# A change to a kernel

A Trainium2 kernel in raw Bass. Each change is traced through the code before it is run; then its result is given, and at the end why.

## The inputs

From the reference program:

~~~python
D_MODEL = 1024
BATCH = 1
SEQ = 512
DEPTH = 2
HEAD_DIM = 64
H_A = 8
KV_RANK = 128
H_IDX = 8
D_IDX = 64
TOPK_MAX = 256
H_B = 8
Q_BLOCK = 128
N_BUCKETS = 32
T5_MAX_DIST = 128
G_C = 8
CHUNK = 128
C_WIDTH = G_C * HEAD_DIM
G_D = 8
D_WIDTH = G_D * HEAD_DIM
CONV_W = 3
D_FF = 2816
N_EVEN = (DEPTH + 1) // 2
N_ODD = DEPTH // 2
ALPHA = (2.0 * DEPTH) ** 0.25
BETA = (8.0 * DEPTH) ** -0.25
LN_EPS = 1e-5
EVEN_WIDTHS = (H_A * HEAD_DIM, KV_RANK, H_IDX * D_IDX, D_IDX, H_IDX,
               H_B * HEAD_DIM, H_B * HEAD_DIM, H_B * HEAD_DIM, H_B)
ODD_WIDTHS = (C_WIDTH, C_WIDTH, D_WIDTH, D_WIDTH, D_WIDTH)
EVEN_PROJ = sum(EVEN_WIDTHS)
ODD_PROJ = sum(ODD_WIDTHS)
EVEN_MIX = H_A * HEAD_DIM + H_B * HEAD_DIM
ODD_MIX = C_WIDTH + D_WIDTH
DEPTH_2 = 1
CTX_LEN = 256
GRID_W = 64
ATT_HEADS = 8
ATT_KV_HEADS = 2
ATT_GROUP = ATT_HEADS // ATT_KV_HEADS
ATT_HEAD_DIM = 64
ATT_WIDTH = ATT_HEADS * ATT_HEAD_DIM
ATT_KV_WIDTH = ATT_KV_HEADS * ATT_HEAD_DIM
ROPE_THETA = 10000.0
def setup_inputs(seed=0):
    out = dict(first_inputs(seed))
    for name, value in second_inputs(seed + 1).items():
        if name != "x":
            out[name + "_2"] = value
    return out
def setup_inputs(seed=0):
    import zlib
    import numpy as np
    out = dict(_drawn_inputs(seed))
    spreads = {}
    factors = {'rel_bias': 3.224,
     'od_sgu_g': 8.0,
     'od_sgu_b': 3.558,
     'ctx_2': 6.271,
     'c_ctx_2': 2.825,
     'b_mod_2': 2.71,
     'g_norm1_2': 8.0,
     'g_q_2': 8.0,
     'g_k_2': 8.0,
     'lb_raw_2': 8.0,
     'g_hg_2': 8.0,
     'g_norm2_2': 8.0,
     'g_final_2': 2.732}
    for name, (base, spread) in spreads.items():
        noise = np.random.default_rng([zlib.crc32(name.encode()), seed]).standard_normal(out[name].shape)
        drawn = base * np.exp(spread * noise) if base else spread * noise
        out[name] = __import__('jax').numpy.asarray(drawn.astype(out[name].dtype))
    for name, factor in factors.items():
        out[name] = (out[name] * factor).astype(out[name].dtype)
    return out
~~~

## The kernel

This version passes the check below. Parts that the changes do not touch are left out, as marked.

~~~python
import math
from contextlib import ExitStack
import concourse.bass as bass
import numpy as np
from concourse import mybir
F32 = mybir.dt.float32
F32R = mybir.dt.float32r
U8 = mybir.dt.uint8
ALU = mybir.AluOpType
ACT = mybir.ActivationFunctionType
AX = mybir.AxisListType
P = 128
D = 1024
KD = D // P
# ... lines 15 to 17 left out
HEADS, HD = 8, 64
D_IDX = 64
# ... lines 20 to 43 left out
        self.before, self.next = before, None
        self.loaded, self.high, self.low, self.used = signals
# ... lines 46 to 55 left out
def build(nc, A, out):
    with ExitStack() as ctx:
# ... lines 58 to 60 left out
        def sb(name, shape, dt=F32, at=None):
# ... lines 62 to 68 left out
        def keep(name, shape, dt=F32):
# ... lines 70 to 79 left out
        ident = keep("ident", [P, P])
        mean_of = keep("mean_of", [P, P])
# ... lines 82 to 86 left out
        psum = ctx.enter_context(nc.psum_tensor("psum", [P, 8 * T], F32))
        bank = [psum[:, b * T:(b + 1) * T] for b in range(8)]
        signals = ([sem(f"w_loaded{s}") for s in range(RAW)], sem("w_high"), sem("w_low"), sem("w_used"))
        W, before = {}, None
# ... lines 91 to 99 left out
        def prefetch(sp, w):
            for s in range(RAW):
                if w.before:
                    sp.wait_ge(w.low, w.before.c0 + max(range(s, w.before.n, RAW)) + 1)
                load_chunk(sp, w, s, s)
        def stream_in(sp, w):
            full = w.n // RAW
            with sp.Fori(1, full) as i:
                for s in range(RAW):
                    sp.wait_ge(w.low, i * RAW + (w.c0 + s - RAW + 1))
                    load_chunk(sp, w, s, i * RAW + s)
            for c in range(full * RAW, w.n):
                sp.wait_ge(w.low, w.c0 + c - RAW + 1)
# ... lines 113 to 121 left out
        def split_low(dve, w, i, j):
            s = j % RAW
            dve.wait_ge(w.high, i * RAW + (w.c0 + j + 1))
            nc.vector.tensor_tensor(w_lo[:, s % SPLIT, 0:w.cols], raw[:, s, 0:w.cols],
                                    w_hi[:, s % SPLIT, 0:w.cols].bitcast(F32), ALU.subtract).then_inc(w.low, 1)
# ... lines 127 to 149 left out
        def products(pe, w, slot, right, acc, k0=0, first=True, last=True):
# ... lines 151 to 161 left out
        class Stage(Part):
# ... lines 163 to 183 left out
            def chunk(self, pe, i, j):
# ... lines 185 to 189 left out
                pe.wait_ge(w.low, i * RAW + (w.c0 + j + 1))
                products(pe, w, j, self.right, bank[b][:, :], k0=part * w.kt, first=part == 0, last=part == self.per - 1)\
                    .then_inc(w.used, 1)
            def first_chunks(self, pe):
                w, lag = self.w, KD // 2
                for k in range(w.kt + lag):
                    if k < w.kt:
                        pe.wait_ge(x_ready, self.x_base + k + 1)
                    for j, kj in ((0, k), (1, k - lag)):
                        if kj == 0:
                            pe.wait_ge(acc_free[j], self.free_at(0, j))
                            pe.wait_ge(w.low, w.c0 + j + 1)
# ... lines 202 to 226 left out
            def low(self, dve, i, j, ahead):
                if ahead:
                    split_low(dve, self.w, i, j + SPLIT)
                elif self.follow:
                    split_low(dve, self.follow.w, 0, i * RAW + j + SPLIT - self.w.n)
# ... lines 232 to 245 left out
        at = ARENA
        hT, at = sb("ev_hT", [P, EV_N, T], at=at)
        near, at = sb("near_bias", [P, HEADS, 2 * P], at=at)
        far, at = sb("far_bias", [P, HEADS], at=at)
        ATT = at
        relb, at = sb("relb", [N_BUCKETS, HEADS], at=at)
        relrep, at = sb("relrep", [N_BUCKETS, HEADS, P], at=at)
        onehot, at = sb("onehot", [N_BUCKETS, SKEW], at=at)
        brow, at = sb("brow", [P, HEADS, SKEW], at=at)
# ... lines 255 to 263 left out
        with nc.Block() as block:
# ... lines 265 to 281 left out
            def _(act):
                for b in range(2):
                    act.sem_inc(acc_free[b], 1)
                act.dma_start(ident[:, :], A["ident"]).then_inc(s_par, 16)
                act.dma_start(mean_of[:, :], A["mean_of"]).then_inc(s_par, 16)
# ... lines 287 to 337 left out
        at = ATT
        w_uk, at = sb("w_uk", [P, 4, P], at=at)
        w_uv, at = sb("w_uv", [P, HEADS, HD], at=at)
        c_tm, at = sb("c_tm", [P, NB, P], at=at)
        v_tm, at = sb("v_tm", [P, NB, HEADS * HD], at=at)
        wtm, at = sb("wtm", [P, NB, HEADS], at=at)
        fq8, at = sb("fq8", [P, NB, HEADS], at=at)
        cumf, at = sb("cumf", [HEADS, T], at=at)
        causal, at = sb("causal", [P, P], at=at)
        ncum8, at = sb("ncum8", [P, HEADS, T], at=at)
        score, at = sb("score", [P, T], at=at)
        pTa, at = sb("pTa", [P, NB, 4, P], at=at)
        pTb, at = sb("pTb", [P, 2, NB, P], at=at)
        Xa, at = sb("addend", [P, 3, T], at=at)
# ... lines 352 to 386 left out
        with nc.Block() as block:
# ... lines 388 to 393 left out
            def _(pool):
# ... lines 395 to 400 left out
                for i in range(NB):
                    w = (i + 1) * P
                    for k in range(UNITS):
# ... lines 404 to 407 left out
                        if k < HEADS:
                            nc.gpsimd.tensor_scalar(X[:, 0:w], ncum8[:, h, 0:w], 1.0, fq8[:, i, h:h + 1],
                                                    ALU.mult, ALU.add).then_inc(a["zero"], 1)
# ... lines 411 to 413 left out
                        else:
# ... lines 415 to 420 left out
                            nc.gpsimd.tensor_tensor(X[:, w - n:w], mneg[:, w - n:w], near[:, h, 2 * P - n:2 * P],
                                                    ALU.add).then_inc(a["addend"], 1)
# ... lines 423 to 428 left out
            def _(act):
                f = hT[0:HEADS, EV_MISC, :]
                cf = A["place"]["b_f"]
                nc.scalar.activation(lf[:, 0, :], f, ACT.Abs, bias=cols[0:HEADS, cf:cf + 1]).then_inc(a["lsig"], 1)
                act.wait_ge(a["lsig"], 1)
                nc.scalar.activation(lf[:, 1, :], lf[:, 0, :], ACT.Exp, scale=-1.0).then_inc(a["lsig"], 1)
                act.wait_ge(a["lsig"], 2)
                nc.scalar.activation(lf[:, 2, :], lf[:, 1, :], ACT.Ln, bias=1.0).then_inc(a["lsig"], 1)
                for h in range(HEADS):
                    act.wait_ge(a["spread"], h + 1)
                    nc.scalar.activation(ncum8[:, h, :], bank[h % 2][:, :], ACT.Copy, scale=-8.0).then_inc(a["spread_out"], 1)
                def b5_out(n, dst, scale=1.0):
                    act.wait_ge(a["b5"], n)
                    nc.scalar.activation(dst, bank[5][:, :].rearrange("p (h q) -> p h q", h=4), ACT.Copy,
                                         scale=scale).then_inc(a["b5_out"], 1)
# ... lines 444 to 462 left out
                for s in range(UNITS * NB + 8):
                    i, k = s // UNITS, s % UNITS
                    if i < NB:
# ... lines 466 to 469 left out
                        if k < HEADS and i + 1 < NB:
# ... lines 471 to 475 left out
                            nc.scalar.activation(rbuf[:, k % 2, 0:w], bank[job % 3][:, 0:w], ACT.Relu,
                                                 scale=float(D_IDX) ** -0.5).then_inc(a["relu"], 1)
# ... lines 478 to 493 left out
            def _(dve):
# ... lines 495 to 506 left out
                nc.vector.tensor_scalar(cumf[:, :], hT[0:HEADS, EV_MISC, :], cols[0:HEADS, cf:cf + 1], 0.0,
                                        ALU.add, ALU.min).then_inc(a["cumf"], 1)
# ... lines 509 to 535 left out
                def o_low(src, i, half, done, number, sig):
                    dve.wait_ge(done, number)
# ... lines 538 to 541 left out
                for s in range(UNITS * NB + 9):
                    i, k = s // UNITS, s % UNITS
                    v = s - 2
                    if 0 <= v < UNITS * NB:
                        dve.wait_ge(a["exp"], v + 1)
                        nc.vector.reciprocal(stat[:, 2, v:v + 1], stat[:, 1, v:v + 1]).then_inc(a["recip"], 1)
                    if i < NB:
                        w = (i + 1) * P
                        kind, _, h = job_of(i, k)
# ... lines 551 to 555 left out
                        nc.vector.tensor_tensor_reduce(
                            out=tl[:, s % RING, 0:w], in0=bank[job % 3][:, 0:w], in1=Xa[:, s % 3, 0:w],
                            scale=-1.0 if kind == "a" else -float(HD) ** -0.5, scalar=3.0e38, op0=ALU.add, op1=ALU.min,
# ... lines 559 to 581 left out
            def _(pe):
# ... lines 583 to 589 left out
                for h in range(HEADS):
                    if h >= 2:
                        pe.wait_ge(a["spread_out"], h - 1)
                    nc.tensor.matmul(bank[h % 2][:, :], ident[0:HEADS, h:h + 1].to_broadcast([HEADS, P]), cumf[:, :],
                                     start=True, stop=True).then_inc(a["spread"], 1)
# ... lines 595 to 617 left out
                def turn(i, k):
# ... lines 619 to 624 left out
                    for j in range(i + 1):
                        mm = nc.tensor.transpose(bank[3 + u % 2][:, blk(j)], tl[:, u % RING, blk(j)], ident[:, :])
# ... lines 627 to 681 left out
        hidH, at = sb("hidH", [P, NFF, T], F32R, at=HID)
        hidL, at = sb("hidL", [P, NFF, T], F32R, at=at)
        scratch = at - 9 * T * 4
        sq, at_s = sb("sq", [P, 2, T], at=scratch)
        stat_cols, at_s = sb("stat_cols", [P, 5, NB], at=at_s)
        yt, at_s = sb("y", [P, 3, T], at=at_s)
        ht, at_s = sb("h", [P, 3, T], at=at_s)
        zsum, at = sb("zsum", [P, T], at=at)
        ab, at = sb("gate_value", [P, 2, T], at=at)
        hid, at = sb("hid", [P, T], at=at)
# ... lines 692 to 694 left out
        csil, at = sb("c_silu", [P, D], at=MOD)
        cctx, at = sb("cctx_silu", [P, D], at=at)
        mod_raw, at = sb("mod_raw", [P, 2, D], at=at)
        mod_part, at = sb("mod_part", [P, RAW, 2], at=at)
        mod_product = psum[:, 2 * T:2 * T + D]
        mod_in = [sem(f"mod_in{s}") for s in range(2)]
        c_in, c_silu, mod_used, mod_kept, mod_evac = map(sem, ("c_in", "c_silu", "mod_used", "mod_kept", "mod_evac"))
        mod_tiles = modT[:, :, :].rearrange("p (i j) v -> p i j v", j=RAW)
        class Modulation:
# ... lines 704 to 730 left out
            def row_sums(self, s, silu, column):
                return nc.vector.tensor_tensor_reduce(out=mod_product, in0=mod_raw[:, s, :], in1=silu[:, :], scale=1.0, scalar=0.0,
                                                      op0=ALU.mult, op1=ALU.add, accum_out=column)
# ... lines 734 to 754 left out
            def finish(self, dve):
                bm = A["place"]["b_mod"]
                dve.wait_ge(mod_kept, self.loops + self.both // RAW + 1)
                for v, n in enumerate((mod_n, mod_ctx)):
                    nc.vector.tensor_tensor(modT[:, 0:n, v], modT[:, 0:n, v], cols[:, bm:bm + n], ALU.add).then_inc(mod_evac, 1)
                dve.wait_ge(mod_evac, 2)
                for n, (scale, v, g) in enumerate(((8, 0, "g1"), (32, 0, "g2"), (8, 1, "g1"))):
                    g0 = A["place"][g]
                    nc.vector.scalar_tensor_tensor(gmod[:, n, :], modT[:, scale:scale + KD, v], 1.0, cols[:, g0:g0 + KD],
                                                   ALU.add, ALU.mult).then_inc(mod_evac, 1)
        s_zsum = sem("z_summed")
        s_out = [sem(f"stored{s}") for s in range(3)]
        nm = {n: sem("norm_" + n) for n in ("off", "pre", "sq", "zsq", "mean", "small", "root", "spread", "sum", "y", "affine",
# ... lines 768 to 777 left out
        class Residual(Stage):
            def __init__(self, w, right, per, gate=None, hidden=None, x_base=None, mods=None):
                super().__init__(w, right, per, x_base)
                self.gate, self.hidden, self.mods = gate, hidden, mods
                ln = gate is None
                self.nt = RAW // per
                self.late = 3 - per
                self.c = {n: take(n, m) for n, m in (("zsum", KD * ln), ("mean", 1 * ln), ("root", 1 * ln), ("off", self.late * ln),
                                                     ("pre", (KD - self.late) * ln), ("sq", KD), ("zsq", KD))}
                if per == 2:
                    self.sums = {t: [t - 1] for t in range(1, KD)}
                else:
                    self.sums = {3: [0], 4: [1, 2], 5: [3, 4], 6: [5], 7: [6]}
# ... lines 791 to 798 left out
            def summed_before(self, i, t0):
                if not isinstance(i, int):
                    return [t0 - 1]
                return [t - i * self.nt for t in self.sums.get(i * self.nt + t0, [])]
# ... lines 803 to 809 left out
            def after_chunk(self, pe, j):
                if j == self.per and self.gate is None:
                    pe.wait_ge(acc_free[0], self.f0[0] + 2)
                    nc.tensor.matmul(bank[6][:, :], mean_of[:, :], xT[:, 0, :], start=True, stop=True).then_inc(nm["mean"], 1)
# ... lines 814 to 828 left out
            def last_low(self, dve):
                self.low(dve, 0, self.w.n - 1, False)
            def scalar(self, act):
                self.first_high(act)
                def chunk(i, j, ahead):
                    if j % self.per == self.per - 1:
                        t0 = j // self.per
                        if isinstance(i, int) and i * self.nt + t0 == self.late and self.gate is None:
                            act.wait_ge(nm["mean"], self.c["mean"] + 1)
                            nc.scalar.activation(bank[6][:, :], bank[6][:, :], ACT.Copy, scale=float(KD)).then_inc(nm["root"], 1)
# ... lines 839 to 846 left out
            def vector(self, dve):
# ... lines 848 to 858 left out
                def prepare(x):
                    dve.wait_ge(nm["root"], self.c["root"] + 1)
                    nc.vector.scalar_tensor_tensor(x, x, ALPHA, bank[6][:, :], ALU.mult, ALU.subtract).then_inc(nm["pre"], 1)
                def add_tile(i, r):
                    self.written(dve, i, r)
                    dve.wait_ge(s_zsum, i * nt + (self.c["zsum"] + r + 1))
                    nc.vector.tensor_tensor(zsum[:, :], zsum[:, :], xT[:, i * nt + r, :], ALU.add).then_inc(s_zsum, 1)
                def add_square(i, r):
                    dve.wait_ge(nm["sq"], i * nt + (self.c["sq"] + r + 1))
                    dve.wait_ge(nm["zsq"], i * nt + (self.c["zsq"] + r + 1))
                    nc.vector.tensor_tensor(zsq[:, :], zsq[:, :], tile_sq[:, r % 2, :], ALU.add).then_inc(nm["zsq"], 1)
                def chunk(i, j, ahead):
# ... lines 871 to 873 left out
                    if j % self.per == self.per - 1:
# ... lines 875 to 883 left out
                            if self.gate is None:
                                add_tile(i, r)
                            add_square(i, r)
                        self.finished(dve, i, j)
                        if shifted:
                            dve.wait_ge(nm["pre"], i * nt + (self.c["pre"] + t0 - self.late + 1))
                            ins = nc.vector.tensor_tensor(x, x, bank[b][:, :], ALU.add)
                        elif self.gate is None:
                            ins = nc.vector.scalar_tensor_tensor(x, x, ALPHA, bank[b][:, :], ALU.mult, ALU.add)
                        else:
                            ins = nc.vector.scalar_tensor_tensor(x, bank[b][:, :], modT[:, i * nt + (self.gate + t0), 0:1], x,
                                                                 ALU.mult, ALU.add)
                        self.emptied(ins, j)
                        if isinstance(i, int) and i * RAW + j == self.w.n - 1:
                            return
                    self.low(dve, i, j, ahead)
                self.after_tiles(dve, chunk)
        def keep_clock(pe, number):
            for _ in range(number):
                nc.tensor.matmul(bank[5][:, 0:P], mean_of[:, :], ident[:, :], start=True, stop=True)
        class Norm(Part):
            def __init__(self, kind, gain, shift, eps, right=None, ready=None, source=None, before=None):
# ... lines 906 to 913 stand in the diff
                self.zsum, self.zsq = count["zsum"], count["zsq"]
                self.ready = ready
            def at(self, name, t):
                return self.c[name] + t + 1
            def tensor(self, pe):
                def zeros(to, start):
                    return nc.tensor.matmul(to[:, 0:NB], mean_of[0:HD, :], ident[0:HD, HD:HD + NB], start=start, stop=not start)
                def column(to, source, stop):
                    for c in range(NB):
                        mm = nc.tensor.matmul(to[:, c:c + 1], source[:, blk(c)], mean_of[:, 0:1], start=False, stop=False)
                    return zeros(to, False) if stop else mm
                def spread(to, row):
                    for c in range(NB):
                        mm = nc.tensor.matmul(to[:, blk(c)], stat_cols[:, row, c:c + 1].to_broadcast([P, P]), ident[:, :],
                                              start=True, stop=True)
                    mm.then_inc(nm["spread"], 1)
                last = KD - 1
                zeros(self.squares, True)
                if self.kind == "ln":
                    zeros(self.sums, True)
                    pe.wait_ge(s_zsum, self.zsum)
# ... lines 935 to 940 stand in the diff
                        column(self.squares, sq[:, t % 2, :], t == last).then_inc(nm["sum"], 1)
                else:
                    pe.wait_ge(nm["zsq"], self.zsq)
                    column(self.squares, zsq, False)
                    pe.wait_ge(nm["sq"], self.before.c["sq"] + KD)
                    column(self.squares, tile_sq[:, last % 2, :], True).then_inc(nm["sum"], 1)
# ... lines 947 to 958 stand in the diff
                if self.source:
                    load_table(ACT.Sqrt)
                    for t in range(KD):
                        act.wait_ge(*self.source(t))
                        if t >= 2:
                            act.wait_ge(nm["sum"], self.at("sum", t - 2))
                        nc.scalar.activation(sq[:, t % 2, :], self.x[:, t, :], ACT.Square).then_inc(nm["sq"], 1)
                e = A["place"]["eps"] + self.eps
                if self.kind == "ln":
                    act.wait_ge(nm["small"], self.at("small", 2))
                    var = stat_cols[:, 1, :]
                else:
                    act.wait_ge(nm["sum"], self.at("sum", KD - 1 if self.source else 0))
                    var = self.squares[:, 0:NB]
                nc.scalar.activation(stat_cols[:, 3, :], var, ACT.Sqrt, bias=cols[:, e:e + 1]).then_inc(nm["root"], 1)
                if self.before:
                    self.before.last_high(act)
                if self.right:
                    for t in range(KD):
# ... lines 978 to 1014 stand in the diff
                        dve.wait_ge(nm["high"], self.at("high", t))
# ... lines 1016 to 1039 stand in the diff
                    if self.kind == "rms" and t >= 3:
                        pool.wait_ge(self.ready[0], self.ready[1] + t - 2)
                    if self.kind == "final":
                        if t >= 3:
                            pool.wait_ge(s_out[t % 3], 16 * (t // 3))
                        ins = nc.gpsimd.tensor_scalar(dst, yt[:, t % 3, :], self.gain(t), 1.0, ALU.mult, ALU.mult)
                    else:
                        ins = nc.gpsimd.tensor_scalar(dst, yt[:, t % 3, :], self.gain(t), self.shift(t), ALU.mult, ALU.add)
                    ins.then_inc(nm["affine"], 1)
        class Up(Stage):
            def __init__(self, w, x_base, taps=None, mods=None):
                super().__init__(w, X, 1, x_base)
                self.taps, self.mods = taps, mods
                conv = taps is not None
# ... lines 1054 to 1060 left out
            def scalar(self, act):
                load_table(ACT.Silu)
                self.first_high(act)
                def tile(i, j, ahead):
# ... lines 1065 to 1069 left out
                    else:
# ... lines 1071 to 1074 left out
                        nc.scalar.activation(value if j % 2 else gate, bank[j % 2][:, :], ACT.Copy,
                                             scale=self.tap(i, j, 2)).then_inc(ff["tap"], 1)
# ... lines 1077 to 1091 left out
            def vector(self, dve):
                self.first_low(dve)
                def tile(i, j, ahead):
                    b = j % 2
                    if self.taps is not None:
                        acc, y = bank[b], ab[:, b, :]
                        dve.wait_ge(ff["tap"], i * RAW + (self.c["tap"] + j + 1))
                        nc.vector.scalar_tensor_tensor(y[:, 1:T], acc[:, 0:T - 1], self.tap(i, j, 1), y[:, 1:T],
                                                       ALU.mult, ALU.add).then_inc(ff["conv"], 1)
                        dve.wait_ge(ff["conv"], i * RAW + (self.c["conv"] + j + 1))
                        self.emptied(nc.vector.scalar_tensor_tensor(y[:, 2:T], acc[:, 0:T - 2], self.tap(i, j, 0), y[:, 2:T],
                                                                    ALU.mult, ALU.add), j)
# ... lines 1104 to 1113 left out
                    self.low(dve, i, j, ahead)
# ... lines 1115 to 1131 left out
        class Store(Part):
            def __init__(self, norm):
                self.norm = norm
            def sync(self, sp):
                for t in range(KD):
                    sp.wait_ge(nm["affine"], self.norm.at("affine", t))
# ... lines 1138 to 1173 left out
        csq, at = sb("ctx_square", [P, 2, LC], at=place_c)
        czsq, at = sb("ctx_square_sum", [P, LC], at=at)
        crstd, at = sb("ctx_rstd", [P, LC], at=at)
        cy, at = sb("ctx_y", [P, 2, LC], at=at)
        cfull, at = sb("ctx_full", [P, 2, LC], at=at)
        assert at <= MOD
        cx = {n: sem("ctx_" + n) for n in ("sq", "zsq", "mean", "rstd", "y", "high", "full")}
        class Context:
# ... lines 1182 to 1189 left out
            def add_square(self, dve, t):
# ... lines 1191 to 1193 left out
                else:
                    dve.wait_ge(cx["zsq"], t)
                    nc.vector.tensor_tensor(czsq[:, :], czsq[:, :], csq[:, t % 2, :], ALU.add).then_inc(cx["zsq"], 1)
            def mean(self, pe):
                pe.wait_ge(cx["zsq"], KD)
                nc.tensor.matmul(bank[7][:, 0:LC], mean_of[:, :], czsq[:, :], start=True, stop=True).then_inc(cx["mean"], 1)
            def rstd_log(self, act):
                e = A["place"]["eps"] + 1
                act.wait_ge(cx["mean"], 1)
                nc.scalar.activation(crstd[:, :], bank[7][:, 0:LC], ACT.Ln, bias=cols[:, e:e + 1]).then_inc(cx["rstd"], 1)
            def rstd_exp(self, act):
                act.wait_ge(cx["rstd"], 1)
                nc.scalar.activation(crstd[:, :], crstd[:, :], ACT.Exp, scale=-0.5).then_inc(cx["rstd"], 1)
# ... lines 1207 to 1213 left out
            def high(self, act, t):
# ... lines 1215 to 1217 left out
                nc.scalar.activation(cH[:, t, :], cy[:, t % 2, :], ACT.Identity, bias=modT[:, t, 1:2], scale=gmod[:, 2, t:t + 1])\
                    .then_inc(cx["high"], 1)
            def full(self, pool, t):
# ... lines 1221 to 1225 left out
                nc.gpsimd.tensor_scalar(cfull[:, t % 2, :], cy[:, t % 2, :], gmod[:, 2, t:t + 1], modT[:, t, 1:2], ALU.mult, ALU.add)\
                    .then_inc(cx["full"], 1)
            def low(self, dve, t):
                dve.wait_ge(cx["high"], t + 1)
                dve.wait_ge(cx["full"], t + 1)
                nc.vector.tensor_tensor(cL[:, t, :], cfull[:, t % 2, :], cH[:, t, :].bitcast(F32), ALU.subtract).then_inc(c_ready, 1)
        mods, ctx_norm = Modulation(), Context()
        od_hT, at = sb("od_hT", [P, OD_N, T], at=ARENA)
        sgu_w, at = sb("sgu_w", [P, HEADS, P], at=at)
        sgu_b, at = sb("sgu_b", [P, 4, P], at=at)
        sgu_g, at = sb("sgu_g", [P, HEADS * HD], at=at)
        vtm, at = sb("v_gated", [P, NB, HEADS * HD], at=at)
        mixb, _ = sb("mixed", [P, 4, T], at=at)
        vsq, at = sb("v_square", [P, NB, HEADS * HD], at=at)
        vst, at = sb("v_stat", [P, 3, NB * HEADS], at=at)
# ... lines 1241 to 1246 left out
        class OddMixer(Project):
# ... lines 1248 to 1270 left out
            def tensor(self, pe):
# ... lines 1272 to 1275 left out
                for m in range(4):
                    self.tile_out(pe, OD_V + m)
                    for c in range(NB):
                        mm = nc.tensor.transpose(bank[2 + m][:, blk(c)], od_hT[:, OD_V + m, blk(c)], ident[:, :])
# ... lines 1280 to 1297 left out
            def scalar(self, act):
                self.first_high(act)
                k, e = A["place"]["od_conv"], A["place"]["eps"]
                def tap(m):
                    act.wait_ge(o["gz"], m + 1)
                    nc.scalar.activation(od_hT[:, OD_GC + m, :], od_hT[:, OD_Z + m, :], ACT.Copy,
                                         scale=col[:, k + 3 * m + 2, :]).then_inc(o["tap"], 1)
# ... lines 1305 to 1310 left out
                for c in range(OD_N - 1):
# ... lines 1312 to 1322 left out
                    if c == 9:
                        act.wait_ge(o["own"], 8)
                        nc.scalar.activation(vst[:, 2, :], vst[:, 1, :], ACT.Ln, bias=cols[:, e:e + 1], scale=1.0 / HD)\
# ... lines 1326 to 1328 left out
                        nc.scalar.activation(vst[:, 2, :], vst[:, 2, :], ACT.Exp, scale=-0.5).then_inc(o["rstd"], 1)
# ... lines 1330 to 1343 left out
            def vector(self, dve):
# ... lines 1345 to 1351 left out
                def values_in():
# ... lines 1353 to 1357 left out
                    wait(step(nc.vector.tensor_reduce(vst[:, 0, :], groups(vtm), AX.X, ALU.add)))
                def centre():
                    wait(step(nc.vector.tensor_scalar(vst[:, 0, :], vst[:, 0, :], 1.0 / HD, None, ALU.mult)))
                    assert step(nc.vector.tensor_tensor(groups(vtm), groups(vtm), per_group(0), ALU.subtract)) == 7
# ... lines 1362 to 1400 left out
                def low(t):
                    dve.wait_ge(o["high"], t + 1)
                    nc.vector.tensor_tensor(xL[:, t, :], od_hT[:, self.result_tile(t), :], xH[:, t, :].bitcast(F32), ALU.subtract)\
                        .then_inc(x_ready, 1)
# ... lines 1405 to 1441 left out
        sb_hT, at = sb("sb_hT", [P, SB_N, T], at=ARENA)
        sb_hc, at = sb("sb_hc", [P, SB_N - SB_CTX, LC], at=at)
# ... lines 1444 to 1446 left out
        kc, at = sb("gla_kc", [P, U7, LC], at=at)
        lbs, at = sb("gla_lb", [P, 6, U7], at=at)
        gain_hg, at = sb("gla_gain", [P, 1], at=at)
        LEVELS = P.bit_length() - 1
        level_mask, at = sb("gla_masks", [P, 2, LEVELS * P], U8, at=at)
# ... lines 1452 to 1455 left out
        rope, at = sb("rope", [P, 4, T], at=at)
        nrot, at = sb("head_rot", [P, 2, T], at=at)
        nsin, at = sb("head_sin", [P, 2, T], at=at)
        turn64, at = sb("rope_turn", [P, P], at=at)
        mean64, at = sb("mean_of_head", [P, P], at=at)
        sec_par = sem("sec_par")
        class ProjectBoth(Stage):
# ... lines 1463 to 1467 left out
            def tensor(self, pe):
                w = self.w
                def tile(i, j):
                    pe.wait_ge(acc_free[j % 2], self.free_at(i, j))
                    pe.wait_ge(w.low, i * RAW + (w.c0 + j + 1))
# ... lines 1473 to 1489 left out
            def vector(self, dve):
                self.first_low(dve)
                chunks(dve, self.w.n, lambda i, j, ahead: self.low(dve, i, j, ahead))
# ... lines 1493 to 1495 left out
        kall, at = sb("keys", [P, NK], at=at)
        qst = [xH[:, 4:8, :], xL[:, 4:8, :]]
        kst, at = sb("keys_split", [P, 2, 2, NK], F32R, at=at)
        vall, at = sb("values", [P, KT, P], at=at)
        st2, at = sb("stat2", [P, 3, 32], at=at)
# ... lines 1501 to 1506 left out
        b = {n: sem("sec_" + n) for n in ("scaled", "sq", "mean", "rstd", "gain", "rot", "cos", "sin", "roped", "k_hi", "k_lo", "q_hi",
# ... lines 1508 to 1514 left out
        g = {n: sem("gla_" + n) for n in (
            "lb", "inside", "sig", "fg", "k", "ln", "scan", "diff", "exp",
# ... lines 1517 to 1539 left out
        def lower_bounds_end(dve):
            dve.wait_ge(g["sig"], 5)
            lb_step(dve, nc.vector.tensor_tensor(lbs[:, 3, :], lbs[:, 1, :], lbs[:, 2, :], ALU.add))
            lb_step(dve, nc.vector.reciprocal(lbs[:, 4, :], lbs[:, 3, :]))
            lb_step(dve, nc.vector.tensor_tensor(lbs[:, 0, :], lbs[:, 1, :], lbs[:, 4, :], ALU.mult))
            lb_step(dve, nc.vector.tensor_scalar(lbs[:, 5, :], lbs[:, 0, :], -1.0, 1.0, ALU.mult, ALU.add))
# ... lines 1546 to 1549 left out
        def sum_gates(dve, n):
            u = n // 2
            turn = slice(None, None, 1 if u % 2 == 0 else -1)
            if n == 0:
                dve.wait_ge(g["ln"], 4)
                dve.wait_ge(g["inside"], 2)
            if n % 2 == 0:
                nc.vector.tensor_tensor_scan(bx(u)[:, turn], inside[:, :], bx(u)[:, turn], 0.0, ALU.mult, ALU.add).then_inc(g["scan"], 1)
            else:
                nc.vector.tensor_tensor_scan(bc(u)[:, turn], bc(u)[:, turn], bc(u)[:, turn], 0.0, ALU.add, ALU.bypass)\
# ... lines 1560 to 1568 left out
        def keys_high(act, kv):
            act.wait_ge(b["scaled"], 2)
# ... lines 1571 to 1579 left out
        def queries_high(act, i, kv):
            act.wait_ge(b["scaled"], NT)
# ... lines 1582 to 1596 left out
        with nc.Block() as block:
# ... lines 1598 to 1602 left out
            def _(pool):
# ... lines 1604 to 1606 left out
                for v in range(NR):
                    n = turned(v)
                    pool.wait_ge(b["gain"], v + 1)
# ... lines 1610 to 1615 left out
                for d in range(2):
                    for hd in range(HG):
                        u = 2 * hd + d
                        t = gate(u)
                        for f in (bx(u), bc(u)):
                            nc.gpsimd.tensor_scalar(f, f, lbs[:, 5, t:t + 1], lbs[:, 0, t:t + 1], ALU.mult, ALU.add)\
                                .then_inc(g["fg"], 1)
                        pool.wait_ge(g["fg"], 2 * t + 2)
                        nc.gpsimd.tensor_scalar(kx[:, u, :], bx(u), -1.0, 1.0, ALU.mult, ALU.add).then_inc(g["k"], 1)
                        nc.gpsimd.tensor_scalar(kc[:, u, :], bc(u), -1.0, 1.0, ALU.mult, ALU.add).then_inc(g["k"], 1)
            @block.scalar
            def _(act):
# ... lines 1628 to 1635 left out
                for n in range(NT):
                    act.wait_ge(b["mean"], n + 1)
                    nc.scalar.activation(nrs[:, n, 0:width(n)], mean_bank(n), ACT.Ln, bias=cols[:, e:e + 1]).then_inc(b["rstd"], 1)
                for n in range(NT):
                    act.wait_ge(b["rstd"], n + 1)
                    r = nrs[:, n, 0:width(n)]
                    nc.scalar.activation(r, r, ACT.Exp, scale=-0.5).then_inc(b["rstd"], 1)
# ... lines 1643 to 1647 left out
                def gate_logs():
                    for d in range(2):
                        act.wait_ge(g["k"], 2 * HG * (d + 1))
                        for t in (both(gates_x, d), both(gates_c, d)):
                            nc.scalar.activation(t, t, ACT.Ln).then_inc(g["ln"], 1)
# ... lines 1653 to 1663 left out
                for u in range(U2 + HIGH + 1):
# ... lines 1665 to 1671 left out
                    if u < U2:
# ... lines 1673 to 1675 left out
                        nc.scalar.activation(pr2[:, u % 4, :], wide[:, logit_cols(u)], ACT.Exp, bias=st2[:, 0, u:u + 1],
# ... lines 1677 to 1686 left out
            def _(dve):
# ... lines 1688 to 1691 left out
                for v in range(NR):
                    n = turned(v)
                    dve.wait_ge(b["sq"], n + 1)
                    nc.vector.tensor_scalar(head_tile(n), head_tile(n), gain_of(n), None, ALU.mult).then_inc(b["gain"], 1)
# ... lines 1696 to 1700 left out
                for v in range(NR):
# ... lines 1702 to 1708 left out
                    nc.vector.tensor_tensor(head_tile(turned(v)), nrot[:, v % 2, :], nsin[:, v % 2, :], ALU.add).then_inc(b["roped"], 1)
                for n in range(NT):
                    dve.wait_ge(b["rstd"], NT + n + 1)
                    if n == 1:
                        nc.vector.scalar_tensor_tensor(kall[:, 0:LC], head_tile(n), gain_of(n), nrs[:, n, 0:LC], ALU.mult, ALU.mult)\
                            .then_inc(b["scaled"], 1)
                    else:
                        dve.wait_ge(b["roped"], n if n else 1)
                        nc.vector.tensor_tensor(kall[:, LC:NK] if n == 0 else head_tile(n), head_tile(n), nrs[:, n, :], ALU.mult)\
                            .then_inc(b["scaled"], 1)
# ... lines 1719 to 1722 left out
                for u in range(U2 + HIGH + 2):
                    v = u - 2
                    if 0 <= v < U2:
                        dve.wait_ge(b["exp"], v + 1)
                        nc.vector.reciprocal(st2[:, 2, v:v + 1], st2[:, 1, v:v + 1]).then_inc(b["recip"], 1)
# ... lines 1728 to 1746 left out
            def _(pe):
                for n in range(NT):
# ... lines 1749 to 1751 left out
                    if n == 1:
                        for s in range(2):
                            mm = nc.tensor.transpose(bank[4][:, blk(s)], sb_hc[:, SB_V - SB_CTX, blk(s)], ident[:, :])
                        mm.then_inc(b["v_turned"], 1)
                        for s in range(4):
                            mm = nc.tensor.transpose(bank[5][:, blk(s)], sb_hT[:, SB_V, blk(s)], ident[:, :])
                        mm.then_inc(b["v_turned"], 1)
                for v in range(NR):
                    pe.wait_ge(b["gain"], v + 1)
                    if v >= 2:
                        pe.wait_ge(b["sin"], v - 1)
                    else:
                        pe.wait_ge(b["v_out"], v + 1)
                    nc.tensor.matmul(bank[4 + v % 2][:, :], turn64[:, :], head_tile(turned(v)), start=True, stop=True)\
                        .then_inc(b["rot"], 1)
                pe.wait_ge(b["sin"], 4)
                for n in range(2 * NT):
                    pe.wait_ge(b["rstd"], n + 1)
                    keep_clock(pe, 1)
                def logits(u):
                    i, kv, r = u // 8, (u // 4) % 2, u % 4
                    if u >= 2:
                        pe.wait_ge(b["exp"], u - 1)
                    if i == 0 and r == 0:
                        pe.wait_ge(b["k_hi"], 2 * kv + 2)
                        pe.wait_ge(b["k_lo"], 2 * kv + 2)
                    if r == 0:
                        pe.wait_ge(b["q_lo"], 2 * i + kv + 1)
                    q = qst[kv][:, r, blk(i)]
                    c0 = (u % 2) * 1024
                    for c, k in ((256, slice(0, LC)), (512, slice(LC, NK))):
                        nc.tensor.matmul(wide[:, c0 + c:c0 + c + k.stop - k.start], q, kst[:, kv, 0, k], start=True, stop=False)
                        mm = nc.tensor.matmul(wide[:, c0 + c:c0 + c + k.stop - k.start], q, kst[:, kv, 1, k], start=False, stop=True)
                    mm.then_inc(b["logits"], 1)
                def turn(u):
                    pe.wait_ge(b["norm"], u + 1)
                    if u >= 2:
                        pe.wait_ge(b["prob_out"], turns(u - u % 2 - 1))
                    for j in range(4, KT):
                        mm = nc.tensor.transpose(bank[5][:, blk(2 * (u % 2) + j - 4)], pr2[:, u % 4, blk(j)], ident[:, :])
                    if u % 2:
                        mm.then_inc(b["prob_t"], 1)
                    for j in range(4):
                        mm = nc.tensor.transpose(bank[4 + u % 2 * 2][:, blk(j)], pr2[:, u % 4, blk(j)], ident[:, :])
# ... lines 1796 to 1813 left out
        qe, at = sb("gla_q_decayed", [P, 4, T], at=KEPT)
        state, at = sb("gla_state", [P, 4, NB, P], at=at)
        kd_tm, at = sb("gla_kd_tm", [P, 5, P], at=at)
        mixed, at = sb("gla_mixed", [P, 4, T], at=at)
        aT, at = sb("gla_weights", [P, 2, NB, P], at=at)
# ... lines 1819 to 1833 left out
        def halves(ap, u, n):
            h = P >> (n + 1)
            v = ap.rearrange("p (b t) -> p b t", t=2 * h)
            low, high = v[:, :, 0:h], v[:, :, h:2 * h]
            if u % 2 == 0:
                return high, low, v[:, :, h - 1:h].to_broadcast([P, T // (2 * h), h])
            return low, high, v[:, :, h:h + 1].to_broadcast([P, T // (2 * h), h])
# ... lines 1841 to 1843 left out
        with nc.Block() as block:
# ... lines 1845 to 1853 left out
            def _(pool):
# ... lines 1855 to 1861 left out
                def sum_keys(hd):
# ... lines 1863 to 1866 left out
                    nc.gpsimd.tensor_tensor(ksum, kx[:, 2 * hd, :], kx[:, 2 * hd + 1, :], ALU.add).then_inc(g["ksum"], 1)
# ... lines 1868 to 1878 left out
                    nc.gpsimd.tensor_tensor(mk, halves(kx[:, u, :], u, l)[1], ek, ALU.mult).then_inc(g["mult"], 1)
# ... lines 1880 to 1884 left out
            def _(act):
                def prepare(u):
# ... lines 1887 to 1890 left out
                    for p in range(3):
                        c = p + d
                        nc.scalar.activation(k[:, blk(p)], bx(u)[:, blk(c)], ACT.Exp, bias=bx(u)[:, last(u, c)], scale=-1.0)
                    nc.scalar.activation(k[:, 3 * P:5 * P], bc(u), ACT.Exp, bias=bc(u)[:, last(u, 0, LC)], scale=-1.0)\
# ... lines 1895 to 1906 left out
                def read_out(hd, part):
                    if part == 0:
                        act.wait_ge(g["o"], hd + 1)
                        nc.scalar.activation(osq, bank[6][:, :], ACT.Square, scale=HG_SCALE).then_inc(g["sq"], 1)
                    elif part == 1:
# ... lines 1912 to 1915 left out
                        nc.scalar.activation(ors, bank[7][:, :], ACT.Ln, bias=cols[:, e:e + 1]).then_inc(g["rstd"], 1)
                        act.wait_ge(g["rstd"], 2 * hd + 1)
                        nc.scalar.activation(ors, ors, ACT.Exp, scale=-0.5).then_inc(g["rstd"], 1)
# ... lines 1919 to 1949 left out
            def _(dve):
                def states(u):
# ... lines 1952 to 1958 left out
                    for p in range(3):
                        dve.wait_ge(g["state"], 4 * u + p + 1)
                        nc.vector.scalar_tensor_tensor(S[:, p + 1, :], S[:, p, :], eb[:, u % 2, last(u, chunk_at(u, p))],
                                                       bank[5][:, blk(p + 1)], ALU.mult, ALU.add).then_inc(g["state"], 1)
# ... lines 1963 to 2002 left out
            def _(pe):
                for hd in range(HG):
                    if hd:
                        pe.wait_ge(shared["v_out"], VT + 2 * hd)
                    for c in range(NB):
                        mm = nc.tensor.transpose(bank[3][:, blk(c)], sb_hT[:, SB_I + hd, blk(c)], ident[:, :])
                    mm.then_inc(shared["v_turned"], 1)
                    for c in range(2):
                        mm = nc.tensor.transpose(bank[4][:, blk(c)], sb_hc[:, SB_I - SB_CTX + hd, blk(c)], ident[:, :])
                    mm.then_inc(shared["v_turned"], 1)
                pe.wait_ge(shared["v_out"], VT + 2 * HG)
                def turn(u):
# ... lines 2015 to 2017 left out
                    for p in range(3):
                        nc.tensor.transpose(bank[3][:, blk(p)], kds[u % 2][:, blk(p)], ident[:, :])
                    for p in range(2):
                        mm = nc.tensor.transpose(bank[4][:, blk(p)], kds[u % 2][:, blk(3 + p)], ident[:, :])
                    mm.then_inc(g["kd_turned"], 1)
                def sums(u):
# ... lines 2024 to 2033 left out
                def diagonal(hd):
# ... lines 2035 to 2037 left out
                    elif hd:
# ... lines 2039 to 2057 left out
                def mean(hd):
                    pe.wait_ge(g["sq"], hd + 1)
                    pe.wait_ge(g["diag_out"], min(hd + 2, HG))
                    nc.tensor.matmul(bank[7][:, :], mean_of[:, :], osq, start=True, stop=True).then_inc(g["mean"], 1)
# ... lines 2062 to 2099 left out
def rope_constants():
# ... lines 2101 to 2107 left out
    row = np.repeat(np.arange(n_rows, dtype=np.float32), GRID_W)
# ... lines 2109 to 2113 left out
    scale = np.float32(HD ** -0.5)
# ... lines 2115 to 2218 left out
~~~

## The check

Each version is built for the chip and then run in the instruction-level simulator with its race detector on. The run must end, and the outputs must be finite and agree with the reference within bounds. A version can fail by a data race, a semaphore race, a deadlock, NaN or inf, wrong values, a read of memory that it has not written, or a refusal by the build. The simulator fills memory that was never written with NaN and refuses most reads of bytes that still belong to an earlier tile.

## Change 1, to the kernel above

~~~diff
--- before.py
+++ after.py
@@ -906,8 +906,8 @@
                 self.kind, self.x, self.gain, self.shift, self.eps = kind, xT, gain, shift, eps
                 self.right, self.source, self.before = right, source, before
                 ln = kind == "ln"
-                self.smalls = 5 if ln else 1
-                self.sums, self.squares = bank[4], bank[4 if source else 7]
+                self.smalls = 4 if ln else 1
+                self.sums, self.squares = bank[4], bank[3]
                 self.c = {m: take(m, k) for m, k in (
                     ("mean", 1 * ln), ("small", self.smalls), ("root", 1), ("spread", 2 if ln else 1), ("pre", KD * ln),
                     ("high", KD if right else 0), ("sq", KD if source else 0), ("sum", KD if source else 1), ("y", KD), ("affine", KD))}
@@ -935,6 +935,8 @@
                     column(self.sums, zsum, False)
                     self.before.written(pe, 0, last)
                     column(self.sums, xT[:, last, :], True).then_inc(nm["mean"], 1)
+                    pe.wait_ge(nm["small"], self.at("small", 0))
+                    spread(bank[6], 0)
                 if self.source:
                     for t in range(KD):
                         pe.wait_ge(nm["sq"], self.at("sq", t))
@@ -947,12 +949,9 @@
                 keep_clock(pe, 4)
                 if self.kind == "ln":
                     pe.wait_ge(nm["small"], self.at("small", 3))
-                    spread(bank[6], 2)
-                    pe.wait_ge(nm["small"], self.at("small", 4))
-                    spread(bank[7], 4)
                 else:
                     pe.wait_ge(nm["small"], self.at("small", 0))
-                    spread(bank[6], 2)
+                spread(bank[7], 2)
                 if self.right:
                     keep_clock(pe, 12)
             def scalar(self, act):
@@ -978,37 +977,43 @@
                         act.wait_ge(nm["y"], self.at("y", t))
                         nc.scalar.activation(self.right[0][:, t, :], yt[:, t % 3, :], ACT.Identity, bias=self.shift(t),
                                              scale=self.gain(t)).then_inc(nm["high"], 1)
+                        if self.kind == "ln":
+                            nc.scalar.activation(self.x[:, t, :], yt[:, t % 3, :], ACT.Identity, bias=self.shift(t),
+                                                 scale=self.gain(t)).then_inc(nm["affine"], 1)
             def vector(self, dve):
                 def small(n, ins):
                     ins.then_inc(nm["small"], 1)
                     return self.at("small", n)
                 ln = self.kind == "ln"
+                def centre(t):
+                    if t == 0:
+                        dve.wait_ge(nm["spread"], self.at("spread", 0))
+                    nc.vector.tensor_tensor(self.x[:, t, :], self.x[:, t, :], bank[6][:, :], ALU.add).then_inc(nm["pre"], 1)
                 if ln:
                     dve.wait_ge(nm["mean"], self.at("mean", 0))
                     n = small(0, nc.vector.tensor_scalar(stat_cols[:, 0, :], self.sums[:, 0:NB], -1.0, None, ALU.mult))
                     dve.wait_ge(nm["small"], n)
                     n = small(1, nc.vector.tensor_tensor(stat_cols[:, 1, :], stat_cols[:, 0, :], stat_cols[:, 0, :], ALU.mult))
+                    centre(0)
                     dve.wait_ge(nm["small"], n)
                     dve.wait_ge(nm["sum"], self.at("sum", 0))
                     small(2, nc.vector.tensor_tensor(stat_cols[:, 1, :], self.squares[:, 0:NB], stat_cols[:, 1, :], ALU.subtract))
+                    centre(1)
                 dve.wait_ge(nm["root"], self.at("root", 0))
-                n = small(3 if ln else 0, nc.vector.reciprocal(stat_cols[:, 2, :], stat_cols[:, 3, :]))
+                small(3 if ln else 0, nc.vector.reciprocal(stat_cols[:, 2, :], stat_cols[:, 3, :]))
                 if ln:
-                    dve.wait_ge(nm["small"], n)
-                    small(4, nc.vector.tensor_tensor(stat_cols[:, 4, :], stat_cols[:, 0, :], stat_cols[:, 2, :], ALU.mult))
+                    centre(2)
+                    centre(3)
                 def scaled(t):
                     if t >= 3:
                         dve.wait_ge(nm["affine"], self.at("affine", t - 3))
                         if self.right:
                             dve.wait_ge(nm["high"], self.at("high", t - 3))
                     if t == 0:
-                        dve.wait_ge(nm["spread"], self.at("spread", 0))
-                    nc.vector.tensor_tensor(yt[:, t % 3, :], self.x[:, t, :], bank[6][:, :], ALU.mult)                        .then_inc(nm["pre" if ln else "y"], 1)
-                def moved(t):
-                    if t == 0:
-                        dve.wait_ge(nm["spread"], self.at("spread", 1))
-                    dve.wait_ge(nm["pre"], self.at("pre", t))
-                    nc.vector.tensor_tensor(yt[:, t % 3, :], yt[:, t % 3, :], bank[7][:, :], ALU.add).then_inc(nm["y"], 1)
+                        dve.wait_ge(nm["spread"], self.at("spread", 1 if ln else 0))
+                    if ln:
+                        dve.wait_ge(nm["pre"], self.at("pre", t))
+                    nc.vector.tensor_tensor(yt[:, t % 3, :], self.x[:, t, :], bank[7][:, :], ALU.mult).then_inc(nm["y"], 1)
                 def low(t):
                     if self.right:
                         dve.wait_ge(nm["affine"], self.at("affine", t))
@@ -1016,24 +1021,18 @@
                         full = self.x[:, t, :] if ln else ht[:, t % 3, :]
                         nc.vector.tensor_tensor(self.right[1][:, t, :], full, self.right[0][:, t, :].bitcast(F32),
                                                 ALU.subtract).then_inc(self.ready[0], 1)
-                scaled(0)
-                if ln:
-                    moved(0)
-                for t in range(1, KD):
-                    scaled(t)
-                    if ln and t >= 2:
-                        moved(t - 1)
+                for t in range(KD + 1):
+                    if t < KD:
+                        scaled(t)
+                        if ln and t + 4 < KD:
+                            centre(t + 4)
                     if t == 2 and self.before:
                         self.before.last_low(dve)
-                    if ln and t >= 2:
-                        low(t - 2)
-                    elif not ln:
+                    if t:
                         low(t - 1)
-                if ln:
-                    moved(KD - 1)
-                    low(KD - 2)
-                low(KD - 1)
             def gpsimd(self, pool):
+                if self.kind == "ln" and self.right:
+                    return
                 for t in range(KD):
                     pool.wait_ge(nm["y"], self.at("y", t))
                     dst = self.x[:, t, :] if self.kind == "ln" else ht[:, t % 3, :]
~~~

### Trace

**Step 1. The diff, hunk by hunk.**
- Hunk 1: `smalls` for "ln" goes from 5 to 4. `squares` moves from bank 7 (bank 4 with a source) to bank 3. `sums` stays in bank 4.
- Hunk 2: after the mean column sums, PE waits for small 0 and spreads row 0 of `stat_cols` into bank 6.
- Hunk 3: the late spread is one call, row 2 into bank 7, for every kind.
- Hunk 4: for "ln" with `right`, ACT also writes `self.x[:, t, :]` and increments `affine`. DVE gains `centre(t)`, which adds bank 6 to x in place and increments `pre`. Row 0 stays minus the mean, and row 4 is dropped. `scaled` multiplies by bank 7; `moved` is gone.
- Hunk 5: the DVE loop is rewritten as `range(KD + 1)`. Pool returns early for "ln" with `right`.

**Step 2. Arithmetic of the new "ln" path.** `sums[:, 0:NB]` holds the mean per token, and row 0 holds its negative. `spread` uses the broadcast column as the stationary operand and `ident` as the moving one, so out[m, n] is stat[n] on every partition. Bank 6 therefore holds minus the mean by token.
Row 1 is the square of row 0, so the sign does not matter, and small 2 gives E[x²] minus mean². Row 3 is its root, and row 2 the reciprocal. y = (x − mean)·rstd, then gain and shift: the same function as before. No value fault appears.

**Step 3. Counts.** `small`: increments 0, 1, 2, 3 make four, matching `smalls`. ACT waits `at("small", 2)`, which is base+3; PE waits base+1 and base+4. All come from DVE. Small 1 waits for small 0, small 2 waits for small 1, and small 3 waits for root, which waits for small 2, so no wait is met out of turn.
`spread`: two for "ln", first bank 6, then bank 7, both from PE in order. DVE waits base+1 in `centre(0)` and base+2 in `scaled(0)`. For the other kinds, one increment and `at("spread", 0)`.
`pre`: centres 0, 1, 2, 3, then `centre(t + 4)` for t = 0..3, making eight, as `KD * ln` takes. `affine`: eight from ACT, or eight from Pool where `right` is absent. Counts agree.

**Step 4. Can the early spread form a cycle?** PE waits for small 0, DVE's first instruction after `mean`, which PE has already incremented. `centre(0)` then waits for that spread. PE goes on to `zsq` and `sq`, whose DVE and ACT work belongs to the preceding stage. `sum` frees small 2, ACT makes root, DVE makes small 3, PE makes spread 1, and `scaled(0)` runs. Each link points backwards.
In the loop, `scaled(3)` waits for `affine` and `high` of tile 0. ACT supplies both after `y` 0, already issued. `low(2)` waits for ACT on tile 2, after `scaled(2)`. At t = 8 only `low(7)` remains. No cycle is seen.

**Step 5. Does `centre` overwrite x while another engine still reads it?** The variance needs squares of uncentred x. For tiles whose squares enter `zsq`, DVE itself ran `dve.wait_ge(nm["sq"], ...)` inside `add_square`, so ACT's reads are over. Tile 7's square is read by PE from `tile_sq` after `self.before.c["sq"] + KD`, and `centre(7)` sits behind `scaled(3)`, hence behind root and `sum`.
PE's own read, `column(self.sums, xT[:, last, :], True)`, is behind `mean`, on which DVE waits. The `zsum` additions are earlier DVE reads.
An "ln" norm with a source would have ACT squaring x during `centre(0)`. The "ln" branch dereferences `self.before.written`, so it follows a Residual; the constructor calls are left out, and nothing printed pairs "ln" with a source.

**Step 6. Read after write on one engine.** The vector page warns that DVE's drain does not make its own result visible. `scaled(t)` has `dve.wait_ge(nm["pre"], self.at("pre", t))`. The three `yt` slots are reused only after `affine` and `high` of t − 3. Both readers of y are now ACT instructions, and `affine` is incremented by the second one.

**Step 7. ACT's write of x.** ACT waits for `y` t, after `scaled(t)` has read x[t]. `low(t)` waits for `affine` and `high` before reading x and `right[0]`. The operands are SBUF fp32 with the same gain and shift columns as the adjacent `high` activation, so they are legal. Pool's early return removes Pool's write of x. An "ln" norm without `right` keeps Pool's write, and Pool touches no PSUM.

**Step 8. Bank 6.** In Residual, bank 6 held the mean matmul, ACT's scaled copy and `prepare`'s reads on DVE. The new spread waits for small 0, which DVE issues after those reads and completes after `mean`. As `prepare` signals `pre` and the shifted add waits on it, the reads are finished. The last `centre` precedes later `low` increments that gate the next stage.

**Step 9. Bank 7.** An "ln" norm's last read of it is `scaled(7)`. A following norm with a source spreads there only after squaring every x tile, and `self.source(t)` orders each after its producer; its definition is left out. `Context.mean` also uses bank 7; where it is called is left out, so no overlap is shown. Inside one norm, squares no longer share the bank that is spread.

**Step 10. Bank 3: who else has it?** `zeros(self.squares, True)` is issued by PE with no wait in front. Attention transposes and GLA used bank 3 in earlier blocks, with stages between.
The sharper case is `mod_product = psum[:, 2 * T:2 * T + D]`, banks 2 and 3, written by DVE in `row_sums`, with `mods` handed to Residual. Could DVE still be writing when the next norm zeroes bank 3? The PSUM page makes TensorE write against VectorE write a collision.
PE's last product waits for `w.low` of the last chunk, which DVE increments after its earlier chunk work, so row sums ahead of that split are ordered. Only row sums in the final few chunks would be loose. The calling lines (734–754, 871–873) are left out, so this neither closes nor becomes a finding.
For consecutive norms, bank 3 is read by small 2, or by ACT's root in the other kinds. PE has passed the following `small` wait before the next zeros.

**Step 11. Accumulation bits.** Each of banks 3 and 4 opens with one starting matmul over columns 0 to NB, then adds. Bank 6's starting matmuls between them clear another bank's bits only. The four blocks of a spread are disjoint and accumulate nothing, so clearing their bits is harmless.

**Step 12. Weighing.** No printed line yields a certain failure. The counts, the in-place centring and the moved writer all have their waits. The riskiest new access is the unwaited zeroing of bank 3 beside modulation's scratch; what orders it is `pe.wait_ge(w.low, ...)` before the last product, as far as row sums precede that split. Should the change fail, a PSUM race there comes first. The forecast is a pass.

Verdict before the run: it passes the check (chance of passing: 72 in 100).

### Result

The version failed with a data race.

~~~text
PsumBankConflict: PSUM bank conflict (core 0): PE WRITE(psum) and the earlier DVE WRITE(psum) both use PSUM bank 3, partitions 0-31, and nothing orders them: the earlier instruction is DVE instruction #856 and engine PE is only synchronized with DVE instructions through #850.
Prior Instruction I-5242 : DVE TENSOR_TENSOR_REDUCE wait:S[mod_used]>=62 out=[dt.float32@psum_set+1024:[[4096, 128], [1, 1024]], dt.float32@mod_part_3032_set+7:[[8, 128], [1, 1]]] in=[dt.float32@mod_raw_3031_set+1024:[[2048, 128], [1, 1024]], dt.float32@cctx_silu_3030_set:[[1024, 128], [1, 1024]], 0, 1] isa_opcode=174 verify=True op_name=TENSOR_TENSOR_REDUCE rd1_en=True subdim=0 shape=CustomDveShape.TTSS imm2=0.0 row=2 perf_max=0 stateful=False 
Current Instruction I-6935 :  PE Matmult out=[dt.float32@psum_set+1536:[[4096, 128], [1, 4]]] in=[dt.float32@ident_55_set+64:[[128, 64], [1, 4]], dt.float32@mean_of_56_set:[[128, 64], [1, 128]]] start_tensor_calc=True stop_tensor_calc=False tile_size=(64, 128) tile_position=(0, 0) 
~~~

## Trying a fix

Step 10 named this risk: the late `mod_product` TENSOR_TENSOR_REDUCE, DVE #856, and `zeros(self.squares, True)` share bank 3; PE is synchronized only through #850. The move in hunk 1 set it off. Squares need a bank outside `mod_product`; bank 7, or bank 4 with a source, does that without another wait.

~~~diff
--- before.py
+++ after.py
@@ -908,5 +908,5 @@
                 ln = kind == "ln"
                 self.smalls = 4 if ln else 1
-                self.sums, self.squares = bank[4], bank[3]
+                self.sums, self.squares = bank[4], bank[4 if source else 7]
                 self.c = {m: take(m, k) for m, k in (
                     ("mean", 1 * ln), ("small", self.smalls), ("root", 1), ("spread", 2 if ln else 1), ("pre", KD * ln),
~~~

No norm touches bank 3 any more. Sharing bank 7 with the late spread holds: `small` 3, or 0 for the other kinds, follows the last read of the squares through `root`. With a source the squares stay in bank 4, away from a preceding norm's `scaled` reads. The open risk is `Context.mean`, which writes bank 7, now also read by the source norm's `scaled`; its call is left out. No count changes, so a pass is likely. Chance of passing: 83 in 100.

The patched version passed the check.

The pass confirms that moving the squares out of `mod_product`'s banks removes the overlap; it cures the fault and adds no wait. It does not show which norm clashed or how `Context.mean` is ordered, and the patched version was not run on a chip. Given up is the move of the squares to one bank for every kind; the early spread and `centre` remain.

## Why change 1 failed

The PSUM page of the Trainium skill decides it: two engines' accesses to one bank and quadrant need an order. Before the change the squares lay outside the scratch, so the missing wait was harmless.

On a chip the result can be wrong too (not run): that page reports an error and mostly dropped DVE writes on overlap. A row sum landing after `zeros` would leave products that later matmuls add to.

The trace in hindsight. Step 10 found the right pair, saw that row sums in the "final few chunks" would be loose, and left the question open.

The printed `low` shows why the remainder matters: with `ahead` it splits chunk `j + SPLIT`, so the last chunk's `w.low` is given early, before DVE's work on the chunks between. Where the row sums stand rests on left-out lines; the message shows one, DVE #856, past #850, the last DVE instruction that PE was ordered behind.

Step 12 went wrong in the weighing: it named `pe.wait_ge(w.low, ...)` as "what orders it", limited this to row sums that precede the split, and still forecast a pass with the later ones open. An unwaited write beside another engine's scratch should have outweighed the clean checks of steps 3 to 7.

To carry over. When a change moves an operand to another PSUM bank, list every slice that covers that bank, multi-bank scratch included, and find what orders each access by another engine to the same quadrants of it. A signal given several chunks ahead does not cover work its engine issues afterwards.
